# A change to a kernel

A Trainium2 kernel in raw Bass. Each change is traced through the code before it is run; then its result is given, and at the end why.

## The inputs

From the reference program:

~~~python
D_MODEL = 1024
BATCH = 1
SEQ = 512
DEPTH = 1
N_MEM = 256
D_MIX = D_MODEL
D_MLSTM = D_MIX // 2
N_MLSTM_HEADS = 4
MLSTM_HEAD_DIM = D_MLSTM // N_MLSTM_HEADS
MLSTM_CHUNK = 128
CONV_WIDTH = 5
D_GMLP = D_MIX - D_MLSTM
N_GMLP_GROUPS = 4
GMLP_GROUP_DIM = D_GMLP // N_GMLP_GROUPS
GMLP_CHUNK = 128
N_GATES = 4 * N_MLSTM_HEADS
PROJ_COLS = 4 * D_MLSTM + N_GATES + 2 * D_GMLP
N_XATTN_HEADS = 4
XATTN_HEAD_DIM = D_MODEL // N_XATTN_HEADS
N_EXPERT_GROUPS = 4
EXPERTS_PER_GROUP = 8
N_EXPERTS = N_EXPERT_GROUPS * EXPERTS_PER_GROUP
TOP_K_IN_GROUP = 2
D_EXPERT = D_MODEL // 2
MOE_BLOCK = 128
RMS_EPS = 1e-6
LN_EPS = 1e-5
NEG_INIT = -1e30
DEPTH_2 = 2
N_BRANCH = 4
BRANCH_WIDTH = 256
HEAD_DIM = 64
N_HEADS = BRANCH_WIDTH // HEAD_DIM
MLA_Q_RANK = 256
MLA_KV_RANK = 128
MLA_NOPE_DIM = 64
MLA_ROPE_DIM = 32
MLA_V_DIM = BRANCH_WIDTH // N_HEADS
ROPE_BASE = 10000.0
CONV_CH = BRANCH_WIDTH
CONV_WIDTH_2 = 31
FORGET_BIAS_INIT = 3.0
Q_BLOCK = 128
N_GROUPS = 4
TOP_K = 2
def setup_inputs(seed=0):
    out = dict(first_inputs(seed))
    for name, value in second_inputs(seed + 1).items():
        if name != "x":
            out[name + "_2"] = value
    return out
def setup_inputs(seed=0):
    import zlib
    import numpy as np
    out = dict(_drawn_inputs(seed))
    spreads = {}
    factors = {'conv_b': 4.621,
     'ln_v_b': 3.822,
     'b_rg': 3.634,
     'b_re': 4.284,
     'b_gate_2': 8.0,
     'b_forget_2': 64.0,
     'mla_q_norm_2': 8.0,
     'mla_kv_norm_2': 8.0,
     'conv_b_2': 5.443,
     'conv_ln_g_2': 8.0,
     'conv_ln_b_2': 7.07,
     'b_router_group_2': 6.294,
     'b_router_expert_2': 5.291}
    for name, (base, spread) in spreads.items():
        noise = np.random.default_rng([zlib.crc32(name.encode()), seed]).standard_normal(out[name].shape)
        drawn = base * np.exp(spread * noise) if base else spread * noise
        out[name] = jnp.asarray(drawn.astype(out[name].dtype))
    for name, factor in factors.items():
        out[name] = (out[name] * factor).astype(out[name].dtype)
    return out
~~~

## The kernel

This version passes the check below. Parts that the changes do not touch are left out, as marked.

~~~python
from contextlib import ExitStack
import numpy as np
import concourse.bass as bass
from concourse import mybir
from concourse.alu_op_type import AluOpType as ALU
P = 128
F32 = mybir.dt.float32
F32R = mybir.dt.float32r
HI, LO = 0, 1
I32 = mybir.dt.int32
U32 = mybir.dt.uint32
ACT = mybir.ActivationFunctionType
AX_X = mybir.AxisListType.X
BIG = 1e30
D = 1024
S = 512
DC = D // P
TT = S // P
# ... lines 19 to 22 left out
MAX_BLOCKS = NE + 2 * S // SLOTS
# ... lines 24 to 26 left out
    def __init__(self, nc, name):
        self.nc, self.name, self.stack, self.sems = nc, name, ExitStack(), []
    def __enter__(self):
        return self
    def sb(self, name, shape, dtype=F32, side=None):
        return self.stack.enter_context(self.nc.sbuf_tensor(f"{self.name}_{name}", shape, dtype, side=side))
    def sem(self, name):
        handle = self.nc.alloc_semaphore(f"{self.name}_{name}")
        self.sems.append(handle)
        return handle
# ... lines 37 to 43 left out
    def __init__(self, engine, semaphore):
        self.engine, self.semaphore, self.count = engine, semaphore, 0
# ... lines 46 to 52 left out
    def __init__(self, chunk, operands, rows, n, engine, out):
        self.chunk, self.operands, self.rows, self.n, self.engine, self.out = chunk, operands, rows, n, engine, out
WIDTH = 256
FIRST = 4
def dense(nc, name, k, chunks, items, raw_ring=3, side=None, before=None):
    ps = k["ps"]
# ... lines 59 to 70 left out
        landed = [st.sem(f"weights_landed{i}") for i in range(raw_ring)]
        first_high_ready = st.sem("first_high_ready")
        first_low_ready = st.sem("first_low_ready")
        high_ready = st.sem("high_ready")
        low_ready = st.sem("low_ready")
# ... lines 76 to 90 left out
            def _(sp):
                for c, dram in enumerate(chunks):
                    if c >= raw_ring:
                        wait_low(sp, c - raw_ring)
                    sp.dma_start(raw_of(c), dram).then_inc(landed[c % raw_ring], 16)
# ... lines 96 to 169 left out
def by_token(chunk, hT, t, a, b, engine, out, kc=DC):
    return Item(chunk, lambda w: [(hT[:, p, c, t * P:(t + 1) * P], w[:, q, c, a:b]) for c in range(kc) for p, q in PARTS],
                P, b - a, engine, out)
def by_feature(chunk, hT, a, engine, out, n=S, kc=DC):
    return Item(chunk, lambda w: [(w[:, p, c, a:a + P], hT[:, q, c, 0:n]) for c in range(kc) for p, q in PARTS],
                P, n, engine, out)
def turn(nc, name, k, tiles, src, outs):
    ps = k["ps"]
    with Stage(nc, name) as st:
        full = st.sem("bank_full")
        emptied = [st.sem("emptied_by_act"), st.sem("emptied_by_dve")]
        with nc.Block() as block:
            @block.tensor
            def _(pe):
                for c in range(len(outs)):
# ... lines 185 to 188 left out
                    last.then_inc(full, 1)
            @block.scalar
            def _(act):
                for c in range(0, len(outs), 2):
                    act.wait_ge(full, c + 1)
                    outs[c](nc.scalar, ps[:, c % 8, 0:tiles * P]).then_inc(emptied[0], 1)
            @block.vector
            def _(dve):
                for c in range(1, len(outs), 2):
# ... lines 198 to 207 stand in the diff
        for c in range(self.n):
            for t in range(self.tiles):
                last = self.nc.tensor.transpose(self.bank(c)[:, t * P:(t + 1) * P], self.src(t, c), self.k["ident"][:])
            last.then_inc(self.full, 1)
# ... lines 212 to 222 stand in the diff
            vec.scalar_tensor_tensor(low, self.bank(c), self.factor[:, c:c + 1], high, ALU.mult,
                                     ALU.subtract).then_inc(self.low_ready, 1)
class Split:
    def __init__(self, nc, src, dst, factor):
        self.nc, self.src, self.dst, self.factor, self.n = nc, src, dst, factor, src.shape[1]
    def begin(self, st):
        self.high_ready, self.low_ready = st.sem("split_high_ready"), st.sem("split_low_ready")
    def pe(self, pe):
        pass
    def high(self, act, c):
        self.nc.scalar.activation(self.dst[:, HI, c, :], self.src[:, c, :], ACT.Identity,
                                  scale=self.factor).then_inc(self.high_ready, 1)
# ... lines 235 to 238 left out
def turn_split(nc, name, k, tiles, src, dst, n, factor=None):
# ... lines 240 to 244 left out
            def _(pe):
                turned.pe(pe)
            @block.scalar
            def _(act):
                for c in range(n):
                    turned.high(act, c)
            @block.vector
            def _(dve):
                for c in range(n):
                    turned.low(dve, c)
def plain(nc, out, gain=None):
# ... lines 256 to 262 left out
def rms_rows(nc, name, parts, eps, loads=()):
    with Stage(nc, name) as st:
        junk = st.sb("junk", [P, max(width for _, _, _, width in parts)])
        ss = [st.sb(f"ss{n}", [P, 4, tiles]) for n, (_, _, tiles, _) in enumerate(parts)]
        squared, mean_ready, root_ready, chain = (st.sem(n) for n in ("squared", "mean_ready", "root_ready", "dve_chain"))
        act_chain, landed = st.sem("act_chain"), st.sem("landed")
        with nc.Block() as block:
            @block.sync
            def _(sp):
                for dst, src in loads:
                    sp.dma_start(dst, src).then_inc(landed, 16)
                if loads:
                    sp.wait_ge(landed, 16 * len(loads))
# ... lines 276 to 300 left out
def ln_rows(nc, name, x, out, tiles, width, eps, rows=None):
    with Stage(nc, name) as st:
        stats = st.sb("stats", [P, tiles, width // 256, nc.vector.BN_STATS_DIM])
        mv = st.sb("mv", [P, tiles, nc.vector.BN_AGGR_DIM])
        r = st.sb("r", [P, 3, tiles])
        chain, mean_ready, root_ready = (st.sem(n) for n in ("dve_chain", "mean_ready", "root_ready"))
        with nc.Block() as block:
# ... lines 308 to 329 left out
                    link(last)
            @block.scalar
# ... lines 332 to 414 stand in the diff
        self.column, self.mask, self.row, self.shift, self.add = column, mask, row, shift, add
def causal_units(mask, row=None):
# ... lines 417 to 422 left out
def attention(nc, name, k, kind, units, query, key, value, out, dv, scale, branches=None):
    ps, ident, vec, sca = k["ps"], k["ident"], nc.vector, nc.scalar
    U = len(units)
# ... lines 426 to 435 left out
        low = st.sb("low", [P, 2, U])
# ... lines 437 to 445 left out
        chain = st.sem("dve_chain")
        achain = st.sem("act_chain")
# ... lines 448 to 462 left out
                def _(sp):
                    branches.load_on(sp)
# ... lines 465 to 646 left out
        self.st, self.w_gate_up, self.w_down, self.ff = st, w_gate_up, w_down, ff
        self.n = 3 * 512 // ff
        self.gu, self.wd = {}, {}
        self.landed = [[st.sem(f"{m}_landed{s}") for m in ("gate_up", "down")] for s in range(self.n)]
# ... lines 651 to 668 left out
    def back(self, j):
        per = 2 * DC * self.ff // (TT * D)
        flat = self.gu[j // per][:].rearrange("p m c f -> p (m c f)")
        a = j % per * TT * D
        return flat[:, a:a + TT * D].rearrange("p (t d) -> p t d", t=TT)
class Router:
    def __init__(self, st, w_rg, b_rg, w_re, b_re):
        self.w = st.sb("router", [P, DC, NG + NE])
        self.bias = st.sb("router_bias", [P, NG + NE])
# ... lines 678 to 684 stand in the diff
    TURNS, TAIL = NE // RING, NE % RING
    HALF = FF // 2
    HF = HALF // P
    ident, ps = k["ident"], k["ps"]
    y_dram = nc.dram_tensor(f"{name}_dram_y", [4 * S, D // 2], F32).ap()
    spare_dram = nc.dram_tensor(f"{name}_dram_spare", [4, SLOTS], F32).ap()
    with Stage(nc, name) as st:
# ... lines 692 to 712 left out
        both = st.sb("both", [P, TT, NE])
# ... lines 714 to 716 left out
        weight = st.sb("weight", [P, 2, TT])
# ... lines 718 to 734 left out
        chain = st.sem("dve_chain")
# ... lines 736 to 758 left out
        y_copied = st.sem("y_copied")
# ... lines 760 to 765 stand in the diff
        ps_y = ps[:, 5, :]
# ... lines 767 to 771 left out
        with nc.Block() as block:
            @block.sync
            def _(sp):
                if h_rows is not None:
                    sp.dma_start(rows_dram.rearrange("(t p) d -> p t d", p=P), h_rows).then_inc(rows_stored, 16)
                ring.load_first(sp, ring.late)
                sp.wait_ge(table_ready, 2)
                def refill(turn_, s):
# ... lines 780 to 783 left out
                    sp.wait_ge(y_ready, end)
# ... lines 785 to 793 left out
                for t in range(TT):
                    for j in range(2):
# ... lines 796 to 801 stand in the diff
                for t in range(TT):
                    last = nc.tensor.matmul(ps[:, 5, 0:NE], k["ones"][:], both[:, t, :], start=t == 0, stop=t == TT - 1)
                last.then_inc(counts_ready, 1)
                rank = ps[:, 7, 0:TT * NE].rearrange("p (t e) -> p t e", e=NE)
                nc.tensor.matmul(rank[:, 0:TT, :], k["before"][:], both[:], start=True, stop=False)
                for u in range(1, TT):
                    last = nc.tensor.matmul(rank[:, u:TT, :], k["ones"][:], both[:, 0:TT - u, :], start=False, stop=u == TT - 1)
# ... lines 809 to 868 left out
            def _(act):
# ... lines 870 to 874 left out
                with act.Fori(0, NE) as e:
                    with act.Fori(0, blocks_of(act, e)):
# ... lines 877 to 880 left out
                        for q in range(2):
                            act.wait_ge(hid_turned, g * 2 + (q + 1))
# ... lines 883 to 888 stand in the diff
                vec = nc.vector
                def rounded(out, src, scale, shift, least=0.0):
                    link(vec.tensor_scalar(out[0], src, scale, shift, ALU.mult, ALU.add))
# ... lines 892 to 894 left out
                dve.sem_inc(y_copied, 1)
# ... lines 896 to 994 left out
                dve.wait_ge(choicecur_ready, g)
# ... lines 996 to 1008 stand in the diff
                    nc.gpsimd.tensor_tensor(aside[:], ident[0:1, 0:1], ident[0:1, 0:1], ALU.mult)
# ... lines 1010 to 1034 left out
                with pool.Fori(0, n_pairs) as pair:
                    for p in range(2):
                        n = pair * 2 + p
                        pool.wait_ge(rows_staged, n + 2)
                        gather(n + 3, 1 - p)
                        pool.wait_ge(y_copied, n + 2)
# ... lines 1041 to 1046 stand in the diff
        for name, width in sizes:
            self.at[name] = (n, n + width)
# ... lines 1049 to 1054 stand in the diff
ROWS_ = Columns([("gate_b", 16), ("g_head", 512), ("ln_v_g", 512), ("ln_v_b", 512), ("g_final", 1024), ("inv_freq", 16)]
                + [(f"{n}{l}", w) for l in range(2) for n, w in (("b_forget", 4), ("ln1_g", 1024), ("ln1_b", 1024),
                                                                ("ln2_g", 1024), ("ln2_b", 1024))])
def load(nc, name, pairs):
    with Stage(nc, name) as st:
        landed = st.sem("landed")
        with nc.Block() as block:
            @block.sync
            def _(sp):
                for dst, src in pairs:
                    sp.dma_start(dst, src).then_inc(landed, 16)
                sp.wait_ge(landed, 16 * len(pairs))
def running_log_sigmoid(nc, name, k, f, nf, after_from, b):
    ps = k["ps"]
# ... lines 1069 to 1071 left out
        l1 = st.sb("ln", [P, TT, nf])
# ... lines 1073 to 1075 left out
        achain, ln_ready, ls_ready, summed = (st.sem(n) for n in ("act_chain", "ln_ready", "ls_ready", "summed"))
        with nc.Block() as block:
            @block.scalar
            def _(act):
                link = Chain(act, achain)
                act.preload_act_table_set("natural_log_exp_and_others")
                link(nc.scalar.activation(a[:], f, ACT.Abs))
                link(nc.scalar.activation(e[:], a[:], ACT.Exp, scale=-1.0))
                nc.scalar.activation(l1[:], e[:], ACT.Ln, bias=1.0).then_inc(ln_ready, 1)
# ... lines 1085 to 1097 left out
                    last = nc.tensor.matmul(forward[:, u:TT], k["ones"][:], ls[:, 0:TT - u, 0:after_from],
                                            start=False, stop=u == TT - 1)
                if after_from < nf:
                    nc.tensor.matmul(backward, k["after"][:], ls[:, :, after_from:nf], start=True, stop=False)
                    for u in range(1, TT):
                        last = nc.tensor.matmul(backward[:, 0:TT - u], k["ones"][:], ls[:, u:TT, after_from:nf],
                                                start=False, stop=u == TT - 1)
                last.then_inc(summed, 1)
def spread_rows(nc, name, k, r, n, rows):
    ps = k["ps"]
    with Stage(nc, name) as st:
        full = st.sem("bank_full")
# ... lines 1110 to 1112 left out
            def _(pe):
                for j in range(n):
                    for t in range(TT):
                        last = nc.tensor.matmul(ps[:, j, t * P:(t + 1) * P], r[:, t, j:j + 1].to_broadcast([P, P]),
                                                k["ident"][:], start=True, stop=True)
                    last.then_inc(full, 1)
            @block.scalar
            def _(act):
                for j in range(0, n, 2):
                    act.wait_ge(full, j + 1)
                    nc.scalar.activation(rows[:, j, :], ps[:, j, :], ACT.Identity)
            @block.vector
            def _(dve):
                for j in range(1, n, 2):
                    dve.wait_ge(full, j + 1)
                    nc.vector.tensor_copy(rows[:, j, :], ps[:, j, :])
def mixer_one(nc, k, x, col, i):
    ps, vec, sca = k["ps"], nc.vector, nc.scalar
    H, DH = 4, P
    with Stage(nc, "mix") as sx:
        hT = sx.sb("hT", [P, 2, DC, S], F32R)
        o = sx.sb("o", [P, TT, 512])
        gu = sx.sb("gu", [P, TT, 512])
# ... lines 1136 to 1194 left out
                def _(act):
                    for c in range(8):
                        sca.activation(qk[:, c, :], acc[:, c, :], ACT.Silu, bias=col("conv_b")[:, c:c + 1])
                @block.vector
                def _(dve):
                    vec.tensor_tensor(gates[:], gates[:], k["rows"]["gate_b"].unsqueeze(1).to_broadcast([P, TT, 16]), ALU.add)
# ... lines 1201 to 1205 left out
                rows = sm.sb("rows", [P, 8, S])
# ... lines 1207 to 1209 left out
                    def _(dve):
                        g4 = gates[:].rearrange("p t (q h) -> p t q h", h=4)
                        vec.tensor_copy(f[:].rearrange("p t (q h) -> p t q h", h=4), g4[:, :, 1::2, :]).then_inc(copied, 1)
                        dve.wait_ge(copied, 1)
# ... lines 1214 to 1216 left out
                    def _(dve):
                        g4 = gates[:].rearrange("p t (q h) -> p t q h", h=4)
                        vec.tensor_tensor(r[:].rearrange("p t (q h) -> p t q h", h=4), g4[:, :, 0::2, :],
                                          b[:].rearrange("p t (q h) -> p t q h", h=4), ALU.subtract)
# ... lines 1221 to 1235 left out
                junk = st.sb("junk", [P, P])
                ss = st.sb("ss", [P, 4, TT, H])
                squared, mean_ready, root_ready, chain, act_chain = (
                    st.sem(n) for n in ("squared", "mean_ready", "root_ready", "dve_chain", "act_chain"))
# ... lines 1240 to 1254 left out
                            last = vec.tensor_tensor(o[:, t, :], o[:, t, :], k["rows"]["g_head"], ALU.mult)
# ... lines 1256 to 1271 left out
                def _(pe):
                    for t in range(TT):
                        for g in range(4):
                            last = nc.tensor.matmul(ps[:, t, g * P:(g + 1) * P], k["w_sT"][:, g, :],
                                                    gv[:, t, g * P:(g + 1) * P], start=True, stop=True)
                        last.then_inc(full, 1)
# ... lines 1278 to 1287 left out
def project_onto(nc, name, k, hT, w, x, alpha, before):
    chunks = [chunk_of(w, a, a + WIDTH) for a in range(0, D, WIDTH)]
    items = []
    for c in range(D // WIDTH):
        for t in range(TT):
            xs = x[:, t, c * WIDTH:(c + 1) * WIDTH]
            items.append(by_token(c, hT, t, 0, WIDTH, "dve", lambda eng, src, xs=xs: eng.scalar_tensor_tensor(
# ... lines 1295 to 1301 stand in the diff
    step = DC // FIRST
    last_of = lambda c: (c + 1) * TT
    with Stage(nc, name) as st:
# ... lines 1305 to 1307 left out
        stats = st.sb("stats", [P, TT, n_chunks, vec.BN_STATS_DIM])
        mv = st.sb("mv", [P, TT, vec.BN_AGGR_DIM])
        r = st.sb("r", [P, 5, TT])
        landed = [st.sem(f"weights_landed{n}") for n in range(RAW)]
        first_high_ready, first_low_ready = st.sem("first_high_ready"), st.sem("first_low_ready")
        (router_landed, high_ready, low_ready, bank_full, summed, chain, mean_ready, root_ready, factors_ready, normed,
         turned, out_by_act, out_by_dve, routed) = (st.sem(n) for n in (
             "router_landed", "high_ready", "low_ready", "bank_full", "summed", "dve_chain", "mean_ready", "root_ready",
# ... lines 1316 to 1321 stand in the diff
        def wait_low(engine, c):
            if c == 0:
                engine.wait_ge(first_low_ready, FIRST)
            else:
                engine.wait_ge(low_ready, c)
        logits = ps[:, 4, 0:TT * (NG + NE)].rearrange("p (t n) -> p t n", t=TT)
        with nc.Block() as block:
            @block.sync
            def _(sp):
                def load(c):
                    sp.dma_start(raw[:, c % RAW], chunks[c]).then_inc(landed[c % RAW], 16)
                for c in range(RAW):
                    load(c)
# ... lines 1335 to 1340 stand in the diff
                    wait_low(sp, c - RAW)
                    load(c)
                ring.load_first(sp, ring.early)
                if store is not None:
                    for t in range(TT):
                        sp.wait_ge(normed, t + 1)
                        sp.dma_start(store[t * P:(t + 1) * P], rows(t)).then_inc(stored[t % 2], 16)
                    for n in range(2):
                        sp.wait_ge(stored[n], 16 * TT // 2)
# ... lines 1350 to 1446 left out
            def _(dve):
# ... lines 1448 to 1453 left out
                def low(c):
                    dve.wait_ge(high_ready, c)
                    vec.tensor_tensor(w[:, c % 2, LO], raw[:, c % RAW], w[:, c % 2, HI], ALU.subtract).then_inc(low_ready, 1)
# ... lines 1457 to 1462 stand in the diff
                    link(vec.bn_stats(stats[:, t, c, :], xs))
                def factors(t):
                    at = slice(t, t + 1)
                    link(vec.bn_aggr(mv[:, t, :], stats[:, t]))
                    if bias is None:
                        link(vec.scalar_tensor_tensor(r[:, 4, at], mv[:, t, 0:1], mv[:, t, 0:1], mv[:, t, 1:2], ALU.mult, ALU.add))
                        vec.tensor_scalar(r[:, 0, at], r[:, 4, at], eps, None, ALU.add).then_inc(mean_ready, 1)
                    else:
                        vec.tensor_scalar(r[:, 0, at], mv[:, t, 1:2], eps, None, ALU.add).then_inc(mean_ready, 1)
                    dve.wait_ge(root_ready, t + 1)
                    if bias is None:
                        vec.reciprocal(r[:, 2, at], r[:, 1, at]).then_inc(factors_ready, 1)
# ... lines 1475 to 1528 left out
        hT = sx.sb("hT", [P, 2, DC, S], F32R)
# ... lines 1530 to 1565 left out
def rope_tables(nc, k, positions, cs):
    vec, sca = nc.vector, nc.scalar
# ... lines 1568 to 1572 left out
    with Stage(nc, "rope") as st:
# ... lines 1574 to 1576 left out
        landed, chain, ready, sined = (st.sem(n) for n in ("landed", "dve_chain", "ready", "sined"))
        with nc.Block() as block:
            @block.sync
            def _(sp):
                sp.dma_start(pi[:], positions).then_inc(landed, 16)
# ... lines 1582 to 1596 left out
            @block.scalar
            def _(act):
# ... lines 1599 to 1605 stand in the diff
    with Stage(nc, name) as sx:
        hT = sx.sb("hT", [P, 2, DC, S], F32R)
        merged = sx.sb("merged", [P, DC, S])
        with Stage(nc, name + "a") as sa:
# ... lines 1610 to 1616 left out
            with Stage(nc, name + "v") as sc:
# ... lines 1618 to 1649 left out
                        return e.tensor_tensor(fxf[:, t, :], src[:, 256:260], k["rows"][f"b_forget{l}"], ALU.add)
# ... lines 1651 to 1653 left out
                def taps(dve, c, emptied):
# ... lines 1655 to 1663 left out
                    for j in range((c - 2) * 4, min(31, (c - 1) * 4)):
                        for q in range(2):
# ... lines 1666 to 1670 left out
                            else:
                                dve.wait_ge(tapped, 2 * (j - 1) + q + 1)
# ... lines 1673 to 1679 stand in the diff
                    with nc.Block() as block:
                        @block.tensor
                        def _(pe):
                            for t in range(TT):
                                for c in range(2):
                                    last = nc.tensor.transpose(ps[:, t, c * P:(c + 1) * P], acc[:, c, t * P:(t + 1) * P], k["ident"][:])
                            last.then_inc(full, 1)
                        @block.vector
                        def _(dve):
                            dve.wait_ge(full, 1)
                            vec.tensor_copy(cn[:], ps[:, 0:TT, 0:256])
# ... lines 1691 to 1771 left out
                            def _(act):
                                for j in range(0, 2 * H, 2):
                                    act.wait_ge(full, j + 1)
                                    sca.activation(qkT[:, j, :], ps[0:96, j, :], ACT.Identity)
                            @block.vector
                            def _(dve):
                                for j in range(1, 2 * H, 2):
                                    dve.wait_ge(full, j + 1)
                                    vec.tensor_copy(qkT[:, j, :], ps[0:96, j, :])
# ... lines 1781 to 1791 left out
            with Stage(nc, name + "f") as sf:
                b = sf.sb("b", [P, TT, 4])
                r = sf.sb("r", [P, TT, 4])
                rows = sf.sb("rows", [P, 4, S])
# ... lines 1796 to 1798 left out
                    def _(dve):
                        vec.tensor_scalar(r[:], b[:], -1.0, None, ALU.mult)
                spread_rows(nc, name + "fr", k, r, 4, rows)
                attention(nc, name + "fa", k, "decayed", causal_units(k["mask_le"], lambda h: rows[:, h, :]),
                          lambda h, t: half(fxqk, 0)(h, t * P, (t + 1) * P), half(fxqk, 2),
                          lambda h, c: fxv[:, c, h * 64:(h + 1) * 64], lambda h, t: ys[:, t, h * 64:(h + 1) * 64],
# ... lines 1805 to 1815 stand in the diff
    def __init__(self, nc, name, k, st, hT, merged, w_gates, w_branch, half_b, minus_b):
        self.nc, self.name, self.k, self.hT, self.merged = nc, name, k, hT, merged
# ... lines 1818 to 1826 left out
        self.landed = [st.sem(f"{name}_landed{n}") for n in range(self.RAW)]
# ... lines 1828 to 1834 left out
        self.act_chain = st.sem(name + "_act_chain")
# ... lines 1836 to 1851 left out
        ps, nc = self.k["ps"], self.nc
# ... lines 1853 to 1908 left out
        vec = self.nc.vector
        def link(instruction):
            self.chained += 1
            instruction.then_inc(self.dve_chain, 1)
            dve.wait_ge(self.dve_chain, self.chained)
# ... lines 1914 to 1928 left out
        nc, ps = self.nc, self.k["ps"]
# ... lines 1930 to 1934 left out
                def _(sp):
                    self.load_first(sp)
# ... lines 1937 to 1952 left out
                def _(dve):
                    dve.wait_ge(high_ready, 1)
                    nc.vector.tensor_tensor(self.yT[:, LO], silu[:], self.yT[:, HI], ALU.subtract)
# ... lines 1956 to 1961 left out
            def _(sp):
                self.load_on(sp)
            @block.tensor
            def _(pe):
                self.pe_steps(pe, 3 * self.units)
            @block.scalar
            def _(act):
                for u in range(self.target, self.units):
                    self.splits(act, "high", 3 * u)
                    self.act_steps(act, 3 * u + 3)
            @block.vector
            def _(dve):
                for u in range(self.target, self.units):
                    self.splits(dve, "low", 3 * u)
                    self.dve_steps(dve, 3 * u + 3)
def program(nc, i, out, dump=None):
    with ExitStack() as ctx:
        ps = ctx.enter_context(nc.psum_tensor("ps", [P, 8, 512], F32))
        with Stage(nc, "all") as st:
            x = st.sb("x", [P, TT, D])
            k = constants(nc, st, ps)
            columns = st.sb("columns", [P, COLS.width])
# ... lines 1984 to 1989 left out
            def row(n):
                a, b = ROWS_.at[n]
                return i["rows"][a:b].partition_broadcast(P)
            def gain_row(n):
                a, b = ROWS_.at[n]
                return i["rows"][a:b]
# ... lines 1996 to 2001 left out
                def _(dve):
                    for l in range(2):
                        for n, w, factor in (("half_b_gate", 32, 0.5), ("minus_b_gate", DC, -1.0)):
                            nc.vector.tensor_scalar(k[n][:, l * w:(l + 1) * w], col(f"b_gate{l}")[:, 0:w], factor, None,
                                                    ALU.mult)
# ... lines 2007 to 2013 left out
                    def _(pool):
                        nc.gpsimd.memset(k["mask_ge"][:], 0.0).then_inc(cleared, 1)
                        pool.wait_ge(cleared, 1)
                        nc.gpsimd.affine_select(k["mask_ge"][:], k["mask_ge"][:], [[1, 2 * S - P]], ALU.is_ge, -BIG, P - S, -1)
# ... lines 2018 to 2025 left out
            with Stage(nc, "m3") as s3:
                router = Router(s3, i["w_rg"][0], i["b_rg"][0], i["w_re"][0], i["b_re"][0])
                rows_dram = nc.dram_tensor("e0_dram_rows", [S, D], F32).ap()
                ring = ExpertRing(nc, s3, i["w_gate_up"][0], i["w_down"][0], 512, 3)
# ... lines 2030 to 2037 stand in the diff
                    router = Router(sr, i["w_router_group_2"][l], i["b_router_group_2"][l], i["w_router_expert_2"][l],
# ... lines 2039 to 2063 stand in the diff
                       ("ln1_g", "ln1_g_2"), ("ln1_b", "ln1_b_2")):
            parts[f"{n}{l}"] = cols_(inputs[src][l])
# ... lines 2066 to 2071 left out
        for n, src in (("b_forget", "b_forget_2"), ("ln1_g", "ln1_g_2"), ("ln1_b", "ln1_b_2"), ("ln2_g", "ln2_g_2"),
                       ("ln2_b", "ln2_b_2")):
# ... lines 2074 to 2079 left out
    layers, experts, rows, width = w.shape
# ... lines 2081 to 2097 left out
    inputs = {n: np.asarray(a) for n, a in inputs.items()}
# ... lines 2099 to 2105 left out
~~~

## The check

Each version is built for the chip and then run in the instruction-level simulator with its race detector on. The run must end, and the outputs must be finite and agree with the reference within bounds. A version can fail by a data race, a semaphore race, a deadlock, NaN or inf, wrong values, a read of memory that it has not written, or a refusal by the build. The simulator fills memory that was never written with NaN and refuses most reads of bytes that still belong to an earlier tile.

## Change 1, to the kernel above

~~~diff
--- before.py
+++ after.py
@@ -198,10 +198,13 @@
                     dve.wait_ge(full, c + 1)
                     outs[c](nc.vector, ps[:, c % 8, 0:tiles * P]).then_inc(emptied[1], 1)
 class TurnSplit:
-    def __init__(self, nc, k, tiles, src, dst, n, factor=None):
+    def __init__(self, nc, k, tiles, src, dst, n, factor=None, bias=None, spare=None):
         self.nc, self.k, self.tiles, self.src, self.dst, self.n, self.factor = nc, k, tiles, src, dst, n, factor
+        self.bias, self.spare = bias, spare
     def begin(self, st):
         self.full, self.high_ready, self.low_ready = (st.sem(n) for n in ("turn_full", "turn_high_ready", "turn_low_ready"))
+        if self.bias is not None:
+            self.away_ready, self.whole_ready = st.sem("turn_away_ready"), st.sem("turn_whole_ready")
     def bank(self, c):
         return self.k["ps"][:, c, 0:self.tiles * P]
     def pe(self, pe):
@@ -212,11 +215,35 @@
     def high(self, act, c):
         act.wait_ge(self.full, c + 1)
         scale = 1.0 if self.factor is None else self.factor[:, c:c + 1]
-        self.nc.scalar.activation(self.dst[:, HI, c, :], self.bank(c), ACT.Identity, scale=scale).then_inc(self.high_ready, 1)
+        high = self.dst[:, HI, c, :]
+        if self.bias is None:
+            self.nc.scalar.activation(high, self.bank(c), ACT.Identity, scale=scale).then_inc(self.high_ready, 1)
+            return
+        if c % 2 == 1:
+            act.wait_ge(self.whole_ready, c // 2 + 1)
+            self.nc.scalar.copy(high, self.spare[:, c, :]).then_inc(self.high_ready, 1)
+            return
+        bias = self.bias[:, c:c + 1]
+        self.nc.scalar.activation(high, self.bank(c), ACT.Identity, scale=scale, bias=bias).then_inc(self.high_ready, 1)
+        act.wait_ge(self.high_ready, c + 1)
+        self.nc.scalar.activation(self.spare[:, c, :], high, ACT.Identity, scale=-1.0, bias=bias).then_inc(self.away_ready, 1)
     def low(self, dve, c):
         vec = self.nc.vector
+        low, high = self.dst[:, LO, c, :], self.dst[:, HI, c, :]
+        if self.bias is not None and c % 2 == 1:
+            dve.wait_ge(self.high_ready, c + 1)
+            vec.tensor_tensor(low, self.spare[:, c, :], high, ALU.subtract).then_inc(self.low_ready, 1)
+            return
+        if self.bias is not None:
+            n = c + 1
+            dve.wait_ge(self.full, n + 1)
+            vec.tensor_scalar(self.spare[:, n, :], self.bank(n), self.factor[:, n:n + 1], self.bias[:, n:n + 1], ALU.mult,
+                              ALU.add).then_inc(self.whole_ready, 1)
+            dve.wait_ge(self.away_ready, c // 2 + 1)
+            vec.scalar_tensor_tensor(low, self.bank(c), self.factor[:, c:c + 1], self.spare[:, c, :], ALU.mult,
+                                     ALU.add).then_inc(self.low_ready, 1)
+            return
         dve.wait_ge(self.high_ready, c + 1)
-        low, high = self.dst[:, LO, c, :], self.dst[:, HI, c, :]
         if self.factor is None:
             vec.tensor_tensor(low, self.bank(c), high, ALU.subtract).then_inc(self.low_ready, 1)
         else:
@@ -332,83 +359,6 @@
             def _(act):
                 act.wait_ge(mean_ready, 1)
                 nc.scalar.activation(r[:, 1], r[:, 0], ACT.Sqrt).then_inc(root_ready, 1)
-def post_norm(nc, name, x, row_g, row_b, eps):
-    vec, sca = nc.vector, nc.scalar
-    with Stage(nc, name) as st:
-        rows = st.sb("rows", [P, 2, D])
-        stats = st.sb("stats", [P, TT, D // 256, vec.BN_STATS_DIM])
-        mv = st.sb("mv", [P, TT, vec.BN_AGGR_DIM])
-        r = st.sb("r", [P, 4, TT])
-        gain_landed, bias_landed, chain, mean_ready, root_ready, factors_ready, normed, scaled = (
-            st.sem(n) for n in ("gain_landed", "bias_landed", "dve_chain", "mean_ready", "root_ready", "factors_ready",
-                                "normed", "scaled"))
-        with nc.Block() as block:
-            @block.sync
-            def _(sp):
-                sp.dma_start(rows[:, 0], row_g.partition_broadcast(P)).then_inc(gain_landed, 16)
-                sp.dma_start(rows[:, 1], row_b.partition_broadcast(P)).then_inc(bias_landed, 16)
-            @block.vector
-            def _(dve):
-                link = Chain(dve, chain)
-                for t in range(TT):
-                    for q in range(D // 256):
-                        last = vec.bn_stats(stats[:, t, q, :], x[:, t, q * 256:(q + 1) * 256])
-                link(last)
-                for t in range(TT):
-                    last = vec.bn_aggr(mv[:, t, :], stats[:, t])
-                link(last)
-                vec.tensor_scalar(r[:, 0], mv[:, :, 1], eps, None, ALU.add).then_inc(mean_ready, 1)
-                dve.wait_ge(root_ready, 1)
-                link(vec.reciprocal(r[:, 2], r[:, 1]))
-                vec.scalar_tensor_tensor(r[:, 3], mv[:, :, 0], -1.0, r[:, 2], ALU.mult, ALU.mult).then_inc(factors_ready, 1)
-                dve.wait_ge(gain_landed, 16)
-                for t in range(TT):
-                    dve.wait_ge(normed, t + 1)
-                    vec.tensor_tensor(x[:, t, :], x[:, t, :], rows[:, 0], ALU.mult).then_inc(scaled, 1)
-            @block.gpsimd
-            def _(pool):
-                pool.wait_ge(bias_landed, 16)
-                for t in range(TT):
-                    pool.wait_ge(scaled, t + 1)
-                    nc.gpsimd.tensor_tensor(x[:, t, :], x[:, t, :], rows[:, 1], ALU.add)
-            @block.scalar
-            def _(act):
-                act.wait_ge(mean_ready, 1)
-                sca.activation(r[:, 1], r[:, 0], ACT.Sqrt).then_inc(root_ready, 1)
-                act.wait_ge(factors_ready, 1)
-                for t in range(TT):
-                    sca.activation(x[:, t, :], x[:, t, :], ACT.Identity, scale=r[:, 2, t:t + 1],
-                                   bias=r[:, 3, t:t + 1]).then_inc(normed, 1)
-def final_norm(nc, name, x, row_g, eps):
-    vec, sca = nc.vector, nc.scalar
-    with Stage(nc, name) as st:
-        row = st.sb("row", [P, D])
-        junk = st.sb("junk", [P, D])
-        ss = st.sb("ss", [P, 4, TT])
-        landed, squared, mean_ready, root_ready, chain, act_chain = (
-            st.sem(n) for n in ("gain_landed", "squared", "mean_ready", "root_ready", "dve_chain", "act_chain"))
-        with nc.Block() as block:
-            @block.sync
-            def _(sp):
-                sp.dma_start(row[:], row_g.partition_broadcast(P)).then_inc(landed, 16)
-            @block.scalar
-            def _(act):
-                link = Chain(act, act_chain)
-                for t in range(TT):
-                    link(sca.activation(junk[:], x[:, t, :], ACT.Square, accum_out=ss[:, 0, t:t + 1]))
-                act.sem_inc(squared, 1)
-                act.wait_ge(mean_ready, 1)
-                sca.activation(ss[:, 2], ss[:, 1], ACT.Sqrt).then_inc(root_ready, 1)
-            @block.vector
-            def _(dve):
-                link = Chain(dve, chain)
-                dve.wait_ge(squared, 1)
-                vec.tensor_scalar(ss[:, 1], ss[:, 0], 1.0 / D, eps, ALU.mult, ALU.add).then_inc(mean_ready, 1)
-                dve.wait_ge(root_ready, 1)
-                link(vec.reciprocal(ss[:, 3], ss[:, 2]))
-                dve.wait_ge(landed, 16)
-                for t in range(TT):
-                    vec.scalar_tensor_tensor(x[:, t, :], x[:, t, :], ss[:, 3, t:t + 1], row[:], ALU.mult, ALU.mult)
 class Unit:
     def __init__(self, head, tile, lo, hi, column, mask=None, row=None, shift=None, add=False):
         self.head, self.tile, self.lo, self.hi = head, tile, lo, hi
@@ -678,7 +628,7 @@
         self.loads = [(self.w[:, :, 0:NG], w_rg.rearrange("(c p) n -> p c n", p=P)),
                       (self.w[:, :, NG:], w_re.rearrange("(c p) n -> p c n", p=P)),
                       (self.bias[:, 0:NG], b_rg.partition_broadcast(P)), (self.bias[:, NG:], b_re.partition_broadcast(P))]
-def moe(nc, name, k, x, rows_dram, h_rows, gain, ring, router, alpha=1.0):
+def moe(nc, name, k, x, rows_dram, h_rows, gain, ring, router, norm, alpha=1.0):
     FF = ring.ff
     NF = FF // P
     RING = ring.n
@@ -760,6 +710,12 @@
         y_stored = [st.sem(f"y_stored{n}") for n in range(2)]
         back_landed = [st.sem(f"back_landed{n}") for n in range(2 * TT)]
         back_used = st.sem("back_used")
+        added = st.sb("added", [P, 6, TT])
+        (centred, squared, mean_ready, root_ready, factors_ready, normed) = (
+            st.sem(n) for n in ("centred", "squared", "mean_ready", "root_ready", "factors_ready", "normed"))
+        if norm.out is not None:
+            norm_rows = ring.gu[2][:].rearrange("p m c f -> p (m c f)")[:, 0:2 * D].rearrange("p (n d) -> p n d", n=2)
+            norm_rows_landed, finished, out_stored = (st.sem(n) for n in ("norm_rows_landed", "finished", "out_stored"))
         ps_turn = ps[:, 0, :]
         ps_gu = [ps[:, 1 + q, 0:HALF] for q in range(2)]
         ps_hid = [ps[:, 3 + q, 0:HF * SLOTS] for q in range(2)]
@@ -796,6 +752,14 @@
                         a = 2 * S * j + 2 * P * t
                         sp.dma_start(ring.back(j)[:, t, :], y_dram[a:a + 2 * P].rearrange("(p h) d -> p (h d)", p=P)
                                      ).then_inc(back_landed[j * TT + t], 16)
+                    if norm.out is not None and t == 0:
+                        for n in range(2):
+                            sp.dma_start(norm_rows[:, n], norm.rows[n].partition_broadcast(P)).then_inc(norm_rows_landed, 16)
+                if norm.out is not None:
+                    for t in range(TT):
+                        sp.wait_ge(finished, t + 1)
+                        sp.dma_start(norm.out[t * P:(t + 1) * P], x[:, t, :]).then_inc(out_stored, 16)
+                    sp.wait_ge(out_stored, 16 * TT)
             @block.tensor
             def _(pe):
                 pe.wait_ge(hot_ready, 1)
@@ -883,6 +847,28 @@
                             nc.scalar.copy(hidT[:, q * HF:(q + 1) * HF].rearrange("p f s -> p (f s)"), ps_hid[q]
                                            ).then_inc(hidT_ready, 1)
                         act.reg_add(done, done, 1)
+                sca = nc.scalar
+                sca.activation(added[:, 5, 0:1], k["ones"][:, 0:1], ACT.Sqrt)
+                junk = ring.back(1)
+                def square(t):
+                    act.wait_ge(centred, t + 1)
+                    sca.activation(junk[:, t, :], x[:, t, :], ACT.Square,
+                                   bias=added[:, 1, t:t + 1] if norm.centre else 0.0,
+                                   accum_out=added[:, 2, t:t + 1]).then_inc(squared, 1)
+                def rescale(t):
+                    act.wait_ge(factors_ready, t + 1)
+                    if norm.centre:
+                        sca.activation(x[:, t, :], x[:, t, :], ACT.Identity, scale=added[:, 4, t:t + 1],
+                                       bias=added[:, 5, t:t + 1]).then_inc(normed, 1)
+                    else:
+                        sca.activation(x[:, t, :], x[:, t, :], ACT.Identity, scale=added[:, 4, t:t + 1]).then_inc(normed, 1)
+                square(0)
+                for t in range(TT):
+                    act.wait_ge(mean_ready, t + 1)
+                    sca.activation(added[:, 3, t:t + 1], added[:, 3, t:t + 1], ACT.Sqrt).then_inc(root_ready, 1)
+                    if t + 1 < TT:
+                        square(t + 1)
+                    rescale(t)
             @block.vector
             def _(dve):
                 link = Chain(dve, chain)
@@ -996,13 +982,49 @@
                 dve.wait_ge(y_stored[0], (g + 4) // 2 * 16)
                 dve.wait_ge(y_stored[1], (g + 3) // 2 * 16)
                 dve.sem_inc(y_copied, 1)
+                def add(t, j):
+                    dve.wait_ge(back_landed[j * TT + t], 16)
+                    if j:
+                        dve.wait_ge(back_used, t + 1)
+                    form = (x[:, t, :], ring.back(j)[:, t, :], weight[:, j, t:t + 1], x[:, t, :], ALU.mult, ALU.add)
+                    if not j:
+                        vec.scalar_tensor_tensor(*form).then_inc(back_used, 1)
+                    elif norm.centre:
+                        link(vec.scalar_tensor_tensor(*form, accum_out=added[:, 0, t:t + 1]))
+                        vec.tensor_scalar(added[:, 1, t:t + 1], added[:, 0, t:t + 1], -1.0 / D, None, ALU.mult).then_inc(centred, 1)
+                    else:
+                        vec.scalar_tensor_tensor(*form).then_inc(centred, 1)
+                def mean(t):
+                    dve.wait_ge(squared, t + 1)
+                    vec.tensor_scalar(added[:, 3, t:t + 1], added[:, 2, t:t + 1], 1.0 / D, norm.eps, ALU.mult, ALU.add
+                                      ).then_inc(mean_ready, 1)
+                def factors(t):
+                    at = slice(t, t + 1)
+                    dve.wait_ge(root_ready, t + 1)
+                    if norm.centre:
+                        link(vec.reciprocal(added[:, 4, at], added[:, 3, at]))
+                        vec.tensor_tensor(added[:, 5, at], added[:, 1, at], added[:, 4, at], ALU.mult).then_inc(factors_ready, 1)
+                    else:
+                        vec.reciprocal(added[:, 4, at], added[:, 3, at]).then_inc(factors_ready, 1)
+                def finish(t):
+                    if norm.out is not None:
+                        dve.wait_ge(normed, t + 1)
+                        if t == 0:
+                            dve.wait_ge(norm_rows_landed, 32)
+                        link(vec.tensor_tensor(x[:, t, :], x[:, t, :], norm_rows[:, 0], ALU.mult))
+                        vec.tensor_tensor(x[:, t, :], x[:, t, :], norm_rows[:, 1], ALU.add).then_inc(finished, 1)
+                add(0, 0)
+                add(0, 1)
                 for t in range(TT):
-                    for j in range(2):
-                        dve.wait_ge(back_landed[j * TT + t], 16)
-                        if j:
-                            dve.wait_ge(back_used, 2 * t + 1)
-                        vec.scalar_tensor_tensor(x[:, t, :], ring.back(j)[:, t, :], weight[:, j, t:t + 1], x[:, t, :],
-                                                 ALU.mult, ALU.add).then_inc(back_used, 1)
+                    if t + 1 < TT:
+                        add(t + 1, 0)
+                    mean(t)
+                    if t + 1 < TT:
+                        add(t + 1, 1)
+                    factors(t)
+                    if t:
+                        finish(t - 1)
+                finish(TT - 1)
             @block.gpsimd
             def _(pool):
                 def step_aside():
@@ -1041,6 +1063,9 @@
                         store(n, p)
                 for n in range(2):
                     pool.wait_ge(rows_gathered[n], n_pairs * 16 + 32 - 16 * n)
+class Norm:
+    def __init__(self, centre, eps, columns, rows, out=None):
+        self.centre, self.eps, self.columns, self.rows, self.out = centre, eps, columns, rows, out
 class Columns:
     def __init__(self, sizes):
         self.at, n = {}, 0
@@ -1049,6 +1074,7 @@
             n += width
         self.width = n
 COLS = Columns([("g_mix", 8), ("g_xattn", 8), ("g_mem", 8), ("g_moe", 8), ("conv_w", 40), ("conv_b", 8), ("b_s", 4)]
+               + [("g_final", 8), ("ln2_g0", 8), ("ln2_b0", 8)]
                + [(f"{n}{l}", w) for l in range(2) for n, w in (("b_gate", 32), ("q_norm", 2), ("kv_norm", 1), ("conv_w2", 62),
                                                                ("conv_b2", 2), ("ln_g2", 2), ("ln_b2", 2),
                                                                ("ln1_g", 8), ("ln1_b", 8))])
@@ -1295,7 +1321,7 @@
                 xs, xs, alpha, src, ALU.mult, ALU.add)))
     dense(nc, name, k, chunks, items, before=before)
 def project_route(nc, name, k, hT, w_dram, x, alpha, before, router, ring, eps, rows, turned_rows, gain, bias=None,
-                  finish=None, store=None, raw_ring=3):
+                  finish=None, store=None, raw_ring=3, residual=None):
     ps, vec, sca = k["ps"], nc.vector, nc.scalar
     chunks = [chunk_of(w_dram, a, a + WIDTH) for a in range(0, D, WIDTH)]
     n_chunks, RAW = len(chunks), raw_ring
@@ -1316,6 +1342,8 @@
              "factors_ready", "normed", "turned", "out_by_act", "out_by_dve", "routed"))
         if finish is not None:
             row_landed, scaled, pool_chain = st.sem("row_landed"), st.sem("scaled"), st.sem("pool_chain")
+        if residual is not None:
+            residual_landed = st.sem("residual_landed")
         if store is not None:
             stored = [st.sem(f"rows_stored{n}") for n in range(2)]
         before.begin(st)
@@ -1335,6 +1363,9 @@
                 for dst, src in router.loads:
                     sp.dma_start(dst, src).then_inc(router_landed, 16)
                 if finish is not None:
+                    sp.wait_ge(before.low_ready, before.n)
+                    for n, r_ in enumerate(residual[1]):
+                        sp.dma_start(residual[0][:, n], r_.partition_broadcast(P)).then_inc(residual_landed, 16)
                     for n in range(2):
                         sp.dma_start(finish[0][:, n], finish[1 + n].partition_broadcast(P)).then_inc(row_landed, 16)
                 for c in range(RAW, n_chunks):
@@ -1457,6 +1488,11 @@
                 def add(c, t):
                     i = c * TT + t
                     xs = x[:, t, c * WIDTH:(c + 1) * WIDTH]
+                    if residual is not None:
+                        if i == 0:
+                            dve.wait_ge(residual_landed, 16 * len(residual[1]))
+                        for r_, op in zip(range(len(residual[1])), (ALU.mult, ALU.add)):
+                            link(vec.tensor_tensor(xs, xs, residual[0][:, r_, c * WIDTH:(c + 1) * WIDTH], op))
                     dve.wait_ge(bank_full, i + 1)
                     vec.scalar_tensor_tensor(xs, xs, alpha, ps[:, i % 8, 0:WIDTH], ALU.mult, ALU.add).then_inc(summed, 1)
                     dve.wait_ge(summed, i + 1)
@@ -1599,7 +1635,7 @@
                 act.wait_ge(ready, 1)
                 sca.activation(cs[:, 0], ang[:, 3], ACT.Sin)
                 sca.activation(cs[:, 1], ang[:, 0], ACT.Sin)
-def token_mixer(nc, name, k, x, col, i, l, router, ring, row):
+def token_mixer(nc, name, k, x, col, i, l, router, ring, row, norm):
     ps, vec, sca = k["ps"], nc.vector, nc.scalar
     alpha = (2.0 * 2) ** 0.25
     H = 4
@@ -1673,7 +1709,7 @@
                                 vec.scalar_tensor_tensor(acc[:, q, :], src, wj, acc[:, q, :], ALU.mult,
                                                          ALU.add).then_inc(tapped, 1)
                 dense(nc, name + "w", k, chunks, items, side=taps,
-                      before=TurnSplit(nc, k, TT, lambda t, c: x[:, t, c * P:(c + 1) * P], hT, DC))
+                      before=TurnSplit(nc, k, TT, lambda t, c: x[:, t, c * P:(c + 1) * P], hT, DC, *norm.columns, spare=merged))
                 with Stage(nc, name + "c") as st:
                     cn = st.sb("cn", [P, TT, 256])
                     full = st.sem("bank_full")
@@ -1805,11 +1841,11 @@
                           64, 64 ** -0.5, branches)
             branches.turn_branch(name + "fx", ys)
             branches.finish()
-        finish = sx.sb("finish", [P, 2, D])
+        spread = merged[:].rearrange("p c s -> p (c s)").rearrange("p (n d) -> p n d", n=4)
         turned_rows = sx.sb("turned_rows", [P, 2, DC, P])
         project_route(nc, name + "o", k, hT, i["w_o_2"][l], x, alpha, Split(nc, merged, hT, 0.5), router, ring, 1e-5,
                       lambda t: x[:, t, :], turned_rows, col(f"ln1_g{l}"), col(f"ln1_b{l}"),
-                      finish=(finish, row(f"ln1_g{l}"), row(f"ln1_b{l}")))
+                      finish=(spread[:, 2:4], row(f"ln1_g{l}"), row(f"ln1_b{l}")), residual=(spread, norm.rows))
 class GatedBranches:
     ORDER = (2, 0, 1, 3)
     RAW, SPLIT = 3, 2
@@ -2030,8 +2066,8 @@
                 cross_attention(nc, k, x, col, i, router, ring, rows_dram)
                 dump and dump("xa", x)
                 ring.place(ring.late)
-                moe(nc, "e0", k, x, rows_dram, None, col("g_moe"), ring, router)
-            final_norm(nc, "m4", x, gain_row("g_final"), 1e-6)
+                norm = Norm(False, 1e-6, (col("g_final"),), (gain_row("g_final"),))
+                moe(nc, "e0", k, x, rows_dram, None, col("g_moe"), ring, router, norm)
             dump and dump("first", x)
             for l in range(2):
                 with Stage(nc, f"r{l}") as sr:
@@ -2039,25 +2075,20 @@
                                     i["b_router_expert_2"][l])
                     rows_dram = nc.dram_tensor(f"e{l + 1}_dram_rows", [S, D], F32).ap()
                     ring = ExpertRing(nc, sr, i["w_exp_gate_up_2"][l], i["w_exp_down_2"][l], 256, 4)
-                    token_mixer(nc, f"t{l}", k, x, col, i, l, router, ring, gain_row)
+                    token_mixer(nc, f"t{l}", k, x, col, i, l, router, ring, gain_row, norm)
                     dump and dump(f"tm{l}", x)
                     ring.place(ring.late)
-                    moe(nc, f"e{l + 1}", k, x, rows_dram, x[:], None, ring, router, (2.0 * 2) ** 0.25)
-                post_norm(nc, f"ln{l}2", x, gain_row(f"ln2_g{l}"), gain_row(f"ln2_b{l}"), 1e-5)
+                    norm = Norm(True, 1e-5, () if l else (col("ln2_g0"), col("ln2_b0")),
+                                (gain_row(f"ln2_g{l}"), gain_row(f"ln2_b{l}")), out[0] if l else None)
+                    moe(nc, f"e{l + 1}", k, x, rows_dram, x[:], None, ring, router, norm, (2.0 * 2) ** 0.25)
                 dump and dump(f"ln{l}2", x)
-            with Stage(nc, "end") as se:
-                stored = se.sem("stored")
-                with nc.Block() as block:
-                    @block.sync
-                    def _(sp):
-                        sp.dma_start(out[0].rearrange("(t p) d -> p t d", p=P), x[:]).then_inc(stored, 16)
-                        sp.wait_ge(stored, 16)
 def columns_of(inputs):
     def cols_(v):
         return v.reshape(-1, P).T
     parts = {"g_mix": cols_(inputs["g_mix"]), "g_xattn": cols_(inputs["g_xattn"]), "g_mem": cols_(inputs["g_mem"]),
              "g_moe": cols_(inputs["g_moe"]), "conv_w": cols_(inputs["conv_w"]), "conv_b": cols_(inputs["conv_b"]),
-             "b_s": inputs["b_s"][0].T}
+             "b_s": inputs["b_s"][0].T, "g_final": cols_(inputs["g_final"]), "ln2_g0": cols_(inputs["ln2_g_2"][0]),
+             "ln2_b0": cols_(inputs["ln2_b_2"][0])}
     for l in range(2):
         for n, src in (("b_gate", "b_gate_2"), ("q_norm", "mla_q_norm_2"), ("kv_norm", "mla_kv_norm_2"),
                        ("conv_w2", "conv_w_2"), ("conv_b2", "conv_b_2"), ("ln_g2", "conv_ln_g_2"), ("ln_b2", "conv_ln_b_2"),
~~~

### Trace

1. The hunks in order.
   - TurnSplit: gains `bias`, `spare`, semaphores `turn_away_ready` and `turn_whole_ready`, and even/odd paths over PSUM banks 0 to 7.
   - `post_norm` and `final_norm` are deleted.
   - `moe`: gains `norm`, `added` [P, 6, TT], six semaphores and, for the last layer, `norm_rows` in `ring.gu[2]` with three more.
   - moe sync: loads the norm rows and stores `out`. moe ACT: square, sqrt, rescale. moe DVE: adds, mean, factors, finish; `back_used` now counts one per t.
   - `Norm` class and three new column groups.
   - `project_route`: `residual`, with a wait on `before.low_ready` and a gain/bias step on `xs`.
   - `token_mixer`: `spare=merged`, and `finish` becomes a view of `merged`.
   - `program`: norms are passed along and the "end" stage goes. `columns_of` gains three entries.

2. TurnSplit with bias, c=0 and 1.
   - ACT: `full`>=1, reads bank 0, writes HI 0, high_ready=1; waits for that; writes `spare[:,0]` = bias - high, away_ready=1. Then high(1) waits whole_ready>=1.
   - DVE low(0): `full`>=2, reads bank 1, writes `spare[:,1]`, whole_ready=1; waits away_ready>=1; low = bank 0 * factor + spare 0. This equals whole - high.
   - ACT then copies spare 1 to HI 1, high_ready=2. DVE low(1) waits high_ready>=2 and subtracts.
   - Middle, c=4: full>=6 for bank 5, whole_ready=3, away_ready>=3. Last, c=6: full>=8, bank 7, whole_ready=4. No index passes 7.

3. Can ACT and DVE meet in one bank? The Trainium skill's PSUM page says two engines on one bank and quadrant collide, even for two reads. ACT reads only even banks, in high(c). DVE reads bank c only after `away_ready, c // 2 + 1`, whose producer follows ACT's own wait on high_ready. Odd banks are read by DVE alone, after `full` says the PE has finished them. ACT's away step reads SBUF. No collision here.

4. Is `spare` ordered? Odd rows go DVE to ACT by whole_ready and back by high_ready. Even rows go ACT to DVE by away_ready. The PE's later reuse of a bank must follow low_ready, as it had to when low(c) read bank c; bank c+1 is read before low_ready c+1 rises, and bank c before low_ready c+1. The wait lines inside `dense` are left out.

5. A new reverse dependency exists: ACT's odd high waits on DVE's preceding even low. Could weight splits interleaved in `dense` make a cycle? That would need DVE to wait, ahead of low(c-1), on a weight step that ACT issues after high(c). The interleaving lines are left out. In `turn_split` both engines go plainly c = 0 to n-1, which is free of a cycle; DVE's whole step needs only the PE. No cycle is visible, and some risk remains.

6. Operands: l=0 passes `*norm.columns` = (g_final,), so bias is None and the factor path runs. l=1 gets the Norm made after l=0, (ln2_g0, ln2_b0). Each column slice is [P,1] and `spare[:, c, :]` is [P,512], equal to the bank. `merged` as scratch: the printed code next uses it through `branches`, in later blocks; the omitted items of this dense show no printed write to it.

7. `spread` = merged's 4096 floats as 4 x 1024. Rows 0-1 take the residual, rows 2-3 the finish. Does its DMA overwrite merged while Split reads it? `sp.wait_ge(before.low_ready, before.n)` with n = shape[1] = 8: each low is after its high in the printed TurnSplit order, and Split has the same high_ready/low_ready pair (its low lines are left out). Sync has already issued RAW = 3 chunk loads and the router loads, so first-chunk splits are not starved. The DMAs cannot precede the last low.

8. Residual: len 1 for l=0 (mult only, wait 16), len 2 for l=1 (mult then add, wait 32, the full total). Each step is linked, then alpha*xs + bank. x arrived from moe normalised but without gain, and the turn applies the same gain by column. Each (c, t) slice is touched once: i = 0 to 15. The values agree.

9. moe adds. add(0,0): back_landed[0], back_used=1. add(0,1): waits back_landed[4], back_used>=1. add(1,0) makes 2, add(1,1) waits 2; the last waits 4. The old 2t+1 counted both adds; `t + 1` matches one increment per t. Printed lines show no other user of `back_used`.

10. ACT against DVE. ACT: square(0), mean_ready 1, sqrt, square(1) needing centred 2, rescale(0) needing factors 1. DVE: add(1,0), mean(0) on squared 1, add(1,1) giving centred 2, factors(0) on root_ready 1. ACT's square(1) needs only add(1,1), which needs mean(0)'s squared 1 and no later ACT step. At t=3 ACT issues no square, rescale(3) needs factors 4, and finish(3) needs normed 4. No cycle.

11. Does `junk = ring.back(1)` overwrite data in use? Square t writes slice t after centred t+1, which follows the add that read that slice. For ff=256, per = 1: back(0)=gu[0], back(1)=gu[1]. For ff=512, per = 2: both are halves of gu[0]. Disjoint in both.

12. The warm-up Sqrt writes `added[:,5,0:1]`, and DVE writes it again in factors(0). Between them stand the later square(0), squared, mean and root_ready. The skill calls ScalarE's queue strict FIFO, and a Sqrt and a Square on ACT both complete ahead through root_ready, with the warm-up first in that queue. The order holds, though it rests on ACT finishing in sequence, not on a semaphore of the warm-up itself.

13. Arithmetic: centred bias = -sum/D; the square sum gives variance; sqrt(var+eps); reciprocal; column 5 = -mean*rstd; rescale gives (x-mean)*rstd. Without centring, bias 0.0 gives RMS. The RAW pairs on DVE from column 0 to column 1 and from column 4 to column 5 are linked. `accum_out` follows an add as second op.

14. `norm_rows`: gu[2] has 2*8*256 = 4096 floats; 2048 are used, and ring.n = 6. Who read gu[2] last? With NE=32 and RING=6 the tail is experts 30 and 31 on slots 0 and 1; slot 2's last expert is 26, earlier. The loads come after the first back reads into gu[0] and gu[1], which must already follow the final experts. The exact waits are left out. DVE waits norm_rows_landed 32, the total of both DMAs.

15. Output: sync waits finished t+1, stores 128 rows of `out[0]`, and waits 64 for four DMAs. The add that increments `finished` is linked behind the multiply. This covers the removed "end" stage.

16. Columns: the three groups are 8 wide in COLS, and the parts are [128,8] each, in the same relative order. SBUF grows by 96 bytes in moe, while the mixer gives back 8 KiB.

17. Weighing: no fault is proved by the printed lines. The riskiest new access is the DMA into `merged`, closed by `sp.wait_ge(before.low_ready, before.n)`. The remaining doubts are the interleaving in `dense` for the biased turn (a deadlock if the orders differ) and the hidden waits ahead of gu[2]. The forecast is a pass.

Verdict before the run: it passes the check (chance of passing: 80 in 100).

### Result

The version passed the check. It also gave the right result on a Trainium2 chip.

## Why change 1 passed

A near version failed with a data race:

~~~text
PsumBankConflict: PSUM bank conflict (core 0): DVE READ(ps) and the earlier Activation READ(ps) both use PSUM bank 1, partitions 0-31, and nothing orders them: the earlier instruction is Activation instruction #970 and engine DVE is only synchronized with Activation instructions through #969.
Prior Instruction I-15512 : ACT Activation wait:S[t1w_turn_full]>=2 out=[dt.float32r@t1_hT_set+512:[[8192, 128], [1, 512]]] in=[dt.float32@ps_set+512:[[4096, 128], [1, 512]], dt.float32@all_columns_set+101:[[346, 128], [1, 1]], dt.float32@all_columns_set+93:[[346, 128], [1, 1]], 0] func=ActivationFunctionType.Identity  update:S[t1w_turn_high_ready]++1
[cut]
~~~

From that version to this one:

~~~diff
--- before.py
+++ after.py
@@ -220,21 +220,24 @@
             self.nc.scalar.activation(high, self.bank(c), ACT.Identity, scale=scale).then_inc(self.high_ready, 1)
             return
+        if c % 2 == 1:
+            act.wait_ge(self.whole_ready, c // 2 + 1)
+            self.nc.scalar.copy(high, self.spare[:, c, :]).then_inc(self.high_ready, 1)
+            return
         bias = self.bias[:, c:c + 1]
         self.nc.scalar.activation(high, self.bank(c), ACT.Identity, scale=scale, bias=bias).then_inc(self.high_ready, 1)
-        if c % 2 == 0:
-            act.wait_ge(self.high_ready, c + 1)
-            self.nc.scalar.activation(self.spare[:, c, :], high, ACT.Identity, scale=-1.0, bias=bias).then_inc(self.away_ready, 1)
+        act.wait_ge(self.high_ready, c + 1)
+        self.nc.scalar.activation(self.spare[:, c, :], high, ACT.Identity, scale=-1.0, bias=bias).then_inc(self.away_ready, 1)
     def low(self, dve, c):
         vec = self.nc.vector
         low, high = self.dst[:, LO, c, :], self.dst[:, HI, c, :]
         if self.bias is not None and c % 2 == 1:
-            dve.wait_ge(self.full, c + 1)
-            vec.tensor_scalar(self.spare[:, c, :], self.bank(c), self.factor[:, c:c + 1], self.bias[:, c:c + 1], ALU.mult,
-                              ALU.add).then_inc(self.whole_ready, 1)
-            dve.wait_ge(self.whole_ready, c // 2 + 1)
             dve.wait_ge(self.high_ready, c + 1)
             vec.tensor_tensor(low, self.spare[:, c, :], high, ALU.subtract).then_inc(self.low_ready, 1)
             return
         if self.bias is not None:
+            n = c + 1
+            dve.wait_ge(self.full, n + 1)
+            vec.tensor_scalar(self.spare[:, n, :], self.bank(n), self.factor[:, n:n + 1], self.bias[:, n:n + 1], ALU.mult,
+                              ALU.add).then_inc(self.whole_ready, 1)
             dve.wait_ge(self.away_ready, c // 2 + 1)
             vec.scalar_tensor_tensor(low, self.bank(c), self.factor[:, c:c + 1], self.spare[:, c, :], ALU.mult,
~~~

The easiest place to break was the biased turn of layer 1, where ACT and DVE share the work on eight PSUM banks. Each bank must have one reader at a time. An odd bank is read by DVE alone, in `vec.tensor_scalar(self.spare[:, n, :], self.bank(n), ...)`. ACT takes the result from SBUF after `act.wait_ge(self.whole_ready, c // 2 + 1)`, through `self.nc.scalar.copy(high, self.spare[:, c, :])`. An even bank is read by ACT first. DVE reads it only after `dve.wait_ge(self.away_ready, c // 2 + 1)`, and the increment's producer follows ACT's own `act.wait_ge(self.high_ready, c + 1)`.

In the near version `high` ran its Identity on odd banks as well. `low` for odd c read the same bank after `dve.wait_ge(self.full, c + 1)` alone, and its wait on `high_ready` stood behind that read. At c = 1 both reads wait only for the PE's count of 2. The message names ACT #970, waiting on `S[t1w_turn_full]>=2`, and a DVE read of bank 1. DVE was ordered only through #969, likely the c = 0 activation that raises `away_ready`; the DVE entry is cut, so its `tensor_scalar` is likely.

The deciding rule is in the Trainium skill's PSUM page, and the message agrees: two engines on one bank and quadrant conflict, even for two reads.

The trace in hindsight. The forecast was right. Step 3 decided it: it named read against read as a collision, gave odd banks to DVE alone and closed even banks with `away_ready`; step 2's counts, high_ready 2 for c = 1 and whole_ready 4 at c = 6, recount correctly. Steps 4, 5, 7, 14 rested partly on left-out lines: the PE's reuse of banks in `dense`, the interleaving of the splits, the low lines of `Split`, and the waits ahead of the loads into `ring.gu[2]`. The passing run found no deadlock in that interleaving and no race at `ring.gu[2]` or `merged`. The chip run gave the right result; it does not show those orders to be safe on every schedule.

To carry over. When PSUM reads are divided between ACT and DVE, list for each bank which engine reads it and which wait orders the second reader after the first reader's completion; a shared wait on the PE's fill count does not order two reads against each other.
